# A change to a kernel

A Trainium2 kernel in Tile for eight cores. Each change is traced through the code before it is run; then its result is given, and at the end why.

## The inputs

From the reference program:

~~~python
D_MODEL = 1024
BATCH = 1
SEQ = 512
DEPTH = 1
SSD_EXPAND = 2
D_INNER = SSD_EXPAND * D_MODEL
SSD_HEAD_DIM = 64
SSD_HEADS = D_INNER // SSD_HEAD_DIM
SSD_GROUPS = 8
D_STATE = 128
SSD_CONV = 4
SSD_CHUNK = 128
SSD_CONV_DIM = D_INNER + 2 * SSD_GROUPS * D_STATE
SSD_NORM_GROUP = D_INNER // SSD_GROUPS
ATTN_WINDOWS = (128, 512, 2048)
ATTN_DILATIONS = (1, 4, 16)
ATTN_N_GROUPS = 3
ATTN_HEADS_PER_GROUP = 8
ATTN_HEAD_DIM = 64
ATTN_BLOCK = 128
ATTN_WIDTH = ATTN_N_GROUPS * ATTN_HEADS_PER_GROUP * ATTN_HEAD_DIM
ATTN_OUT = ATTN_HEADS_PER_GROUP * ATTN_HEAD_DIM
D_FF = 2816
FFN_CONV = 3
EPS = 1e-6
IN_WIDTHS = (D_INNER, SSD_CONV_DIM, SSD_HEADS, ATTN_WIDTH, ATTN_WIDTH, ATTN_WIDTH, D_MODEL, D_MODEL)
IN_SPLITS = tuple(sum(IN_WIDTHS[:i + 1]) for i in range(len(IN_WIDTHS) - 1))
D_IN_PROJ = sum(IN_WIDTHS)
kernel_name = 'hybrid_ssd_dilated_attn_block'
~~~

The reference program's inputs, by name, type and shape, before any split over the cores:

~~~text
x: bfloat16 [1, 512, 1024]
norm1_g: bfloat16 [1, 1024]
w_in: bfloat16 [1, 1024, 12832]
ssd_conv_w: bfloat16 [1, 4, 4096]
ssd_conv_b: bfloat16 [1, 4096]
dt_bias: bfloat16 [1, 32]
a_log: bfloat16 [1, 32]
d_skip: bfloat16 [1, 32]
ssd_norm_g: bfloat16 [1, 2048]
w_ssd_proj: bfloat16 [1, 2048, 1024]
q_norm_g: bfloat16 [1, 64]
k_norm_g: bfloat16 [1, 64]
w_attn_proj: bfloat16 [1, 512, 1024]
w_out: bfloat16 [1, 1024, 1024]
norm2_g: bfloat16 [1, 1024]
w_up: bfloat16 [1, 1024, 5632]
ffn_conv_w: bfloat16 [1, 3, 5632]
ffn_conv_b: bfloat16 [1, 5632]
w_down: bfloat16 [1, 2816, 1024]
~~~

## The kernel

This version passes the check below. Parts that the changes do not touch are left out, as marked.

~~~python
from concourse import mybir
import concourse.bass as bass
A = mybir.AluOpType
AF = mybir.ActivationFunctionType
AX = mybir.AxisListType
BF = mybir.dt.bfloat16
F32 = mybir.dt.float32
FH = mybir.dt.float16
G = [list(range(8))]
NEG = -1e30
EPS = 1e-6
LNEXP, EXPTANH = "natural_log_exp_and_others", "exp_and_others"
Z0, XS0, B0, C0, DT0 = 0, 2048, 4096, 5120, 6144
Q0, K0, V0, GS0, GA0 = 6176, 7712, 9248, 10784, 11808
def input_shard_spec():
    return {}
def kernel(tc, ins, outs):
    nc = tc.nc
    out = outs[0]
    w_in = ins["w_in"]
    with (
        tc.sbuf_pool(name="const", bufs=1) as cp,
# ... lines 23 to 27 left out
    ):
        _n = [0]
        def bank(shape=(128, 512), dt=F32):
            _n[0] += 1
            return pp.tile(list(shape), dt, name=f"bk{_n[0]}", tag="bk")
        def dbank(shape=(128, 1024), dt=F32):
            _n[0] += 1
            return pd.tile(list(shape), dt, name=f"db{_n[0]}", tag="db")
        ident = cp.tile([128, 128], BF, name="ident")
        identh = cp.tile([128, 128], FH, name="identh")
        ones = cp.tile([128, 128], BF, name="ones")
        onesh = cp.tile([128, 128], FH, name="onesh")
        blk = cp.tile([128, 128], BF, name="blk")
        tri = cp.tile([128, 128], BF, name="tri")
        ntri = cp.tile([128, 128], BF, name="ntri")
        maskL = cp.tile([128, 128], BF, name="maskL")
        mask7 = cp.tile([128, 7, 128], BF, name="mask7")
        maskb = cp.tile([128, 256], BF, name="maskb")
        vr1 = cp.tile([10, 128], BF, name="vr1")
        vrow = cp.tile([30, 128], BF, name="vrow")
        vrow2 = cp.tile([24, 128], BF, name="vrow2")
        vc1 = cp.tile([128, 11], F32, name="vc1")
        vcol = cp.tile([128, 30], F32, name="vcol")
        fcol = cp.tile([128, 24], F32, name="fcol")
        xoT = cp.tile([128, 8, 64], F32, name="xoT")
        epst = cp.tile([128, 1], F32, name="epst")
        wssd = wb.tile([128, 16, 1024], BF, name="wssd")
        wat = wb.tile([64, 8, 1024], BF, name="wat")
        wout = wb.tile([128, 8, 1024], BF, name="wout")
        wup = wb.tile([128, 8, 2, 352], BF, name="wup")
        gsr = cp.tile([128, 8, 64], BF, name="gsr")
        gar = cp.tile([128, 8, 64], BF, name="gar")
        yar = cp.tile([64, 8, 64], BF, name="yar")
        ys0 = cp.tile([128, 8, 64], BF, name="ys0")
        ys1 = cp.tile([128, 8, 64], BF, name="ys1")
        R_QK = 8
        R_CW, R_CB, R_NG, R_G2, R_FW, R_FB = 0, 16, 20, 22, 0, 18
        xt = wp.tile([128, 4, 1024], BF, name="xt", tag="t_xt")
        hT = wp.tile([128, 8, 512], FH, name="hT", tag="t_hT")
        wqk = wp.tile([128, 8, 6, 64], BF, name="wqk", tag="t_wqk")
        wxs = wp.tile([128, 8, 256], BF, name="wxs", tag="t_wxs")
        wBC = wp.tile([128, 2, 8, 128], BF, name="wBC", tag="t_wBC")
        wv = wp.tile([128, 8, 3, 64], BF, name="wv", tag="t_wv")
        wz = wp.tile([128, 8, 256], BF, name="wz", tag="t_wz")
        wg = wp.tile([128, 2, 8, 128], BF, name="wg", tag="t_wg")
        xo = wp.tile([64, 1024], BF, name="xo", tag="t_xo")
        junk = [wp.tile([128, 1024], BF, name=f"junk{i}", tag=f"t_j{i}") for i in range(2)]
        xns = [wp.tile([128, 1024], FH, name=f"xn{i}", tag=f"t_xn{i}") for i in range(2)]
        with tc.sbuf_pool(name="pa", bufs=1) as pa, tc.sbuf_pool(name="pa2", bufs=2) as pa2:
            gp = nc.gpsimd
            def sel(t, cmp, base, chan, step, n, fill):
                gp.affine_select(out=t, in_=t, pattern=[[step, n]], compare_op=cmp, fill=fill, base=base, channel_multiplier=chan)
            for c in range(4):
# ... lines 81 to 94 left out
            hb = pa.tile([128, 3, 4], BF, name="hb")
            cw, cb = ins["ssd_conv_w"], ins["ssd_conv_b"]
            fw, fb = ins["ffn_conv_w"], ins["ffn_conv_b"]
            def rows(dst_row, n, src):
                gp.dma_start(out=vrow[dst_row:dst_row + n, :], in_=src)
            for i, nm in enumerate(("dt_bias", "a_log", "d_skip")):
# ... lines 101 to 106 left out
            rows(R_G2, 8, ins["norm2_g"][0, :].rearrange("(k p) -> k p", p=128))
            def wl(dst, base, mul, n):
                nc.sync.dma_start(out=dst, in_=w_in[0, :, bass.ds(pid * mul + base, n)].rearrange("(k p) n -> p k n", p=128))
            wdt = pa.tile([128, 8, 4], BF, name="wdt")
# ... lines 111 to 143 left out
            Qt = [pa.tile([128, 512], FH, name=f"Qt{g}") for g in range(3)]
            K01 = pa.tile([128, 512], FH, name="K01")
            K2 = pa.tile([128, 512], FH, name="K2")
            nc.vector.memset(Qt[0][64:128, :], 0.0)
            nc.vector.memset(Qt[1][0:64, :], 0.0)
            nc.vector.memset(Qt[2][64:128, :], 0.0)
            nc.vector.memset(K2[64:128, :], 0.0)
            uc = {j: pa.tile([128, 515], FH, name=f"uc{j}") for j in (2, 3)}
            for j in uc:
                nc.vector.memset(uc[j][:, 0:3], 0.0)
            gp.memset(mask7[:], 0.0)
            gp.memset(maskb[:], 0.0)
            sel(maskb[:, 0:128], A.is_ge, 0, 1, -1, 128, NEG)
            sel(maskb[:, 128:256], A.is_ge, 0, 1, -1, 128, NEG)
            for i in range(7):
                lo, hi = ((0, 31) if i < 3 else (0, 32) if i == 3 else (1, 32))
                sel(mask7[:, i, :], A.is_ge, -lo, 1, -1, 128, NEG)
                sel(mask7[:, i, :], A.is_ge, hi, -1, 1, 128, NEG)
            def col(r, lo=0, hi=128):
                return vcol[lo:hi, r:r + 1]
            def fcl(r, lo=0, hi=128):
                return fcol[lo:hi, r:r + 1]
            nc.scalar.preload_act_table_set(LNEXP)
            def warm(n, lhsT, rhs):
                wp_ = bank()
                for i in range(n):
                    nc.tensor.matmul(wp_[:].rearrange("p (a b) -> p a b", b=rhs.shape[-1]), lhsT=lhsT, rhs=rhs, start=True, stop=True)
            warm(6, ident[:], ident[:].unsqueeze(1).to_broadcast([128, 4, 128]))
            xT = [dbank((128, 4, 512), FH), dbank((128, 4, 512), FH)]
            sss = [pa.tile([128, 2], F32, name=f"ss{c}") for c in range(4)]
            for c in range(4):
# ... lines 175 to 179 left out
                for c2 in done:
                    ss = sss[c2]
                    nc.scalar.activation(ss[:, 1:2], ss[:, 0:1], AF.Ln, bias=epst[:], scale=1.0 / 1024)
                    rs = pa2.tile([128, 1], F32, name="rs")
# ... lines 184 to 194 left out
            for k in range(8):
                if k % 4 < 2:
                    nc.vector.tensor_scalar(out=hT[:, k, :], in0=xT[k // 4][:, k % 4, :], scalar1=vc1[:, k:k + 1], scalar2=None, op0=A.mult)
                else:
                    nc.scalar.activation(hT[:, k, :], xT[k // 4][:, k % 4, :], AF.Copy, scale=vc1[:, k:k + 1])
            def proj(lhs):
                p = bank()
                for k in range(8):
                    nc.tensor.matmul(p[:], lhsT=lhs(k), rhs=hT[:, k, :], start=k == 0, stop=k == 7)
                return p
            hbf = pa.tile([128, 3, 4], F32, name="hbf")
            dcol = pa.tile([128, 2], F32, name="dcol")
            ea = pa.tile([128, 4], F32, name="ea")
            dx = pa.tile([128, 4, 4], F32, name="dx")
            du = pa.tile([128, 4, 4], F32, name="du")
            dl = pa.tile([128, 4, 4], F32, name="dl")
            dts = pa.tile([128, 4, 4], F32, name="dts")
            apos = pa.tile([128, 4, 4], F32, name="apos")
            ahi = pa.tile([128, 4, 4], BF, name="ahi")
            alo = pa.tile([128, 4, 4], BF, name="alo")
            dtps = []
            def dt_mm():
                dtp = bank()
                for c in range(4):
                    for k in range(8):
                        nc.tensor.matmul(dtp[:, c * 4:c * 4 + 4], lhsT=hT[:, k, c * 128:(c + 1) * 128], rhs=wdt[:, k, :], start=k == 0, stop=k == 7)
                dtps.append(dtp)
            def dt_ew():
# ... lines 223 to 232 left out
                nc.vector.scalar_tensor_tensor(out=dts[:], in0=dx[:], scalar=0.0, in1=dl[:], op0=A.max, op1=A.add)
                nc.vector.tensor_tensor(out=apos[:], in0=dts[:], in1=ea[:].unsqueeze(1).to_broadcast([128, 4, 4]), op=A.mult)
                nc.vector.tensor_copy(ahi[:], apos[:])
                nc.vector.tensor_tensor(out=alo[:], in0=apos[:], in1=ahi[:], op=A.subtract)
            nat = lambda ap: ap.rearrange("p (l r) -> p l r", r=4)
            res = lambda ap: ap.rearrange("p (r l) -> p l r", r=4)
            def qk_a(t):
                p = proj(lambda k: wqk[:, k, 2 * t:2 * t + 2, :].rearrange("p a b -> p (a b)"))
                sq = pa2.tile([128, 512], BF, name="sq")
                nc.scalar.activation(sq[:], p[:], AF.Square)
                sp = bank()
                nc.tensor.matmul(sp[:], lhsT=blk[:], rhs=sq[:], start=True, stop=True)
                return p, sp
            def qk_b(t, p, sp):
                lnv = pa2.tile([128, 512], F32, name="lnv")
                nc.scalar.activation(lnv[:], sp[:], AF.Ln, bias=epst[:], scale=1.0 / 64)
                rsq = lnv
                nc.scalar.activation(rsq[:], lnv[:], AF.Exp, scale=-0.5)
                dsts = (((0, 64, Qt[0], 0), (64, 128, Qt[1], 64)), ((0, 128, K01, 0),), ((0, 64, Qt[2], 0), (64, 128, K2, 0)))[t]
                for lo, hi, d, o in dsts:
                    nc.vector.scalar_tensor_tensor(
                        out=res(d[o:o + hi - lo, :]), in0=nat(p[lo:hi, :]), scalar=vc1[lo:hi, R_QK + t:R_QK + t + 1],
                        in1=nat(rsq[lo:hi, :]), op0=A.mult, op1=A.mult,
                    )
            acs = pa.tile([128, 4, 4], F32, name="acs")
            def ssd_cum():
                acsp = bank()
                nc.tensor.matmul(acsp[:, 0:16], lhsT=tri[:], rhs=ahi[:].rearrange("p c h -> p (c h)"), start=True, stop=False)
                nc.tensor.matmul(acsp[:, 0:16], lhsT=tri[:], rhs=alo[:].rearrange("p c h -> p (c h)"), start=False, stop=True)
                nc.vector.tensor_copy(acs[:].rearrange("p c h -> p (c h)"), acsp[:, 0:16])
            btot = pa.tile([128, 4, 4], F32, name="btot")
            Eb = [pa.tile([128, 2, 384], BF, name=f"E{hp}") for hp in range(2)]
            Lb = pa.tile([128, 4, 512], BF, name="Lb")
            def ssd_decay(hp):
                bc = dbank((128, 2, 512))
                for h2 in range(2):
                    h = 2 * hp + h2
                    for c in range(4):
                        cs = slice(c * 128, (c + 1) * 128)
                        nc.tensor.matmul(bc[:, h2, cs], lhsT=ahi[:, c, h:h + 1].to_broadcast([128, 128]), rhs=ntri[:], start=c == 0, stop=False, skip_group_check=True)
                        nc.tensor.matmul(bc[:, h2, cs], lhsT=alo[:, c, h:h + 1].to_broadcast([128, 128]), rhs=ntri[:], start=False, stop=c == 3, skip_group_check=True)
                nc.vector.tensor_copy(btot[:, :, 2 * hp:2 * hp + 2].rearrange("p c h -> p h c"), bc[:].rearrange("p h (c l) -> p h c l", c=4)[:, :, :, 127])
                nc.scalar.activation(Eb[hp][:], bc[:, :, 128:], AF.Exp)
                return bc
            def ssd_L(hp, bc):
                for h2 in range(2):
                    h = 2 * hp + h2
                    o = bc[:, h2, :].rearrange("p (c l) -> p c l", c=4)
                    nc.tensor.matmul(o, lhsT=tri[:], rhs=ahi[:, :, h:h + 1].to_broadcast([128, 4, 128]), start=False, stop=False, skip_group_check=True)
                    nc.tensor.matmul(o, lhsT=tri[:], rhs=alo[:, :, h:h + 1].to_broadcast([128, 4, 128]), start=False, stop=False, skip_group_check=True)
                    nc.tensor.matmul(o, lhsT=ident[:], rhs=maskL[:].unsqueeze(1).to_broadcast([128, 4, 128]), start=False, stop=True, skip_group_check=True)
                nc.scalar.activation(Lb[:, 2 * hp:2 * hp + 2, :], bc[:], AF.Exp)
            xbc = [pa.tile([128, 512], BF, name=f"xbc{j}") for j in range(4)]
            xsT, BT, CT = xbc[0:2], xbc[2], xbc[3]
            def conv_a(j):
                p = proj(lambda k: wxs[:, k, 128 * j:128 * j + 128])
                acc = pa2.tile([128, 512], F32, name="acc")
                cwc = R_CW + 4 * j
                nc.scalar.activation(acc[:], p[:], AF.Identity, bias=col(R_CB + j), scale=col(cwc + 3))
                for i in range(1, 4):
                    nc.vector.scalar_tensor_tensor(out=acc[:, i:], in0=p[:, 0:512 - i], scalar=col(cwc + 3 - i), in1=acc[:, i:], op0=A.mult, op1=A.add)
                return acc
            diag = pa.tile([128, 2, 5, 128], FH, name="diag")
            def conv_diag():
                for j in (2, 3):
                    for i in range(5):
                        gp.tensor_scalar(out=diag[:, j - 2, i, :], in0=identh[:], scalar1=col(R_CB + j if i == 4 else R_CW + 4 * j + i), scalar2=None, op0=A.mult)
            def conv_u(j):
                p = proj(lambda k: wBC[:, j - 2, k, :])
                nc.scalar.copy(uc[j][:, 3:515], p[:])
                pc = bank()
                for i in range(4):
                    nc.tensor.matmul(pc[:], lhsT=diag[:, j - 2, i, :], rhs=uc[j][:, i:i + 512], start=i == 0, stop=False)
                nc.tensor.matmul(pc[:].rearrange("p (a b) -> p a b", a=4), lhsT=diag[:, j - 2, 4, :], rhs=onesh[:].unsqueeze(1).to_broadcast([128, 4, 128]), start=False, stop=True)
                return pc
            def conv_b(j, acc):
                th = pa2.tile([128, 512], F32, name="th")
                nc.scalar.activation(th[:], acc[:], AF.Tanh)
                nc.vector.scalar_tensor_tensor(out=xbc[j][:], in0=th[:], scalar=1.0, in1=acc[:], op0=A.add, op1=A.mult)
            vs = pa.tile([128, 4, 192], BF, name="vs")
            def v_proj(hh):
                p = bank()
                for r2 in range(2):
                    r = 2 * hh + r2
                    for k in range(8):
                        nc.tensor.matmul(p[:, r2 * 192:r2 * 192 + 192], lhsT=hT[:, k, :].rearrange("p (l r) -> p r l", r=4)[:, r, :],
                                         rhs=wv[:, k, :, :].rearrange("p a b -> p (a b)"), start=k == 0, stop=k == 7)
                nc.scalar.copy(vs[:, 2 * hh:2 * hh + 2, :].rearrange("p a b -> p (a b)"), p[:, 0:384])
            CBT = pa.tile([128, 512], BF, name="CBT")
            X = pa.tile([128, 16, 64], BF, name="X")
            Bs = pa.tile([128, 3, 128], BF, name="Bs")
            CTd = [pa.tile([128, 384], BF, name=f"ctd{h}") for h in range(4)]
            prev = [None]
            def ssd_X():
                xtp = bank((128, 4, 256), BF)
                for c in range(4):
                    cs = slice(c * 128, (c + 1) * 128)
                    for j in range(2):
                        nc.tensor.transpose(xtp[:, c, j * 128:(j + 1) * 128], xsT[j][:, cs], ident[:])
                nc.vector.tensor_tensor(out=X[:], in0=xtp[:].rearrange("p c (h d) -> p (c h) d", h=4), in1=dts[:].rearrange("p c h -> p (c h)").unsqueeze(2).to_broadcast([128, 16, 64]), op=A.mult)
            def ssd_B():
                btp = bank((128, 4, 128), BF)
                for c in range(3):
                    nc.tensor.transpose(btp[:, c, :], BT[:, c * 128:(c + 1) * 128], ident[:])
                nc.scalar.copy(Bs[:], btp[:, 0:3, :])
            def ssd_CB():
                cbp = bank()
                for c in range(4):
                    cs = slice(c * 128, (c + 1) * 128)
                    nc.tensor.matmul(cbp[:, cs], lhsT=BT[:, cs], rhs=CT[:, cs], start=True, stop=True)
                nc.scalar.copy(CBT[:], cbp[:])
                for h in range(4):
                    gp.tensor_tensor(out=CTd[h][:], in0=CT[:, 128:], in1=Eb[h // 2][:, h % 2, :], op=A.mult)
                for h in range(4):
                    nc.vector.tensor_tensor(out=Lb[:, h, :], in0=Lb[:, h, :], in1=CBT[:], op=A.mult)
            dec = pa.tile([128, 4, 4], F32, name="dec")
            cdec = pa.tile([128, 4, 4], F32, name="cdec")
            def ssd_dec():
                nc.vector.tensor_tensor(out=dec[:], in0=btot[:], in1=acs[:], op=A.add)
                nc.scalar.activation(dec[:], dec[:], AF.Exp)
                nc.scalar.activation(cdec[:], btot[:], AF.Exp)
            def ssd_states():
                Xd = pa.tile([128, 12, 64], BF, name="Xd")
                nc.vector.tensor_tensor(out=Xd[:], in0=X[:, 0:12, :], in1=dec[:, 0:3, :].rearrange("p c h -> p (c h)").unsqueeze(2).to_broadcast([128, 12, 64]), op=A.mult)
                stp = [bank(), bank()]
                for c in range(3):
                    nc.tensor.matmul(stp[c // 2][:, (c % 2) * 256:(c % 2) * 256 + 256], lhsT=Bs[:, c, :], rhs=Xd[:, 4 * c:4 * c + 4, :].rearrange("p h d -> p (h d)"), start=True, stop=True)
                Pf = None
                for c in range(1, 4):
                    src = stp[(c - 1) // 2][:, ((c - 1) % 2) * 256:((c - 1) % 2) * 256 + 256]
                    P = pa.tile([128, 256], BF, name=f"P{c}")
                    if c == 1:
                        nc.vector.tensor_copy(P[:], src)
                    else:
                        pm = pa.tile([128, 4, 64], F32, name=f"pm{c}")
                        nc.vector.tensor_tensor(out=pm[:], in0=Pf.rearrange("p (h d) -> p h d", h=4), in1=cdec[:, c - 1, :].unsqueeze(2).to_broadcast([128, 4, 64]), op=A.mult)
                        Pn = pa.tile([128, 256], F32, name=f"Pf{c}")
                        nc.vector.tensor_tensor(out=Pn[:], in0=pm[:].rearrange("p h d -> p (h d)"), in1=src, op=A.add)
                        gp.tensor_copy(P[:], Pn[:])
                        src = Pn[:]
                    Pf = src
                    prev.append(P)
            def ssd_y(j):
                yp = bank()
                for c in range(4):
                    cs = slice(c * 128, (c + 1) * 128)
                    for h2 in range(2):
                        h = 2 * j + h2
                        o = yp[64 * h2:64 * h2 + 64, cs]
                        nc.tensor.matmul(o, lhsT=X[:, 4 * c + h, :], rhs=Lb[:, h, cs], start=True, stop=c == 0)
                        if c:
                            nc.tensor.matmul(o, lhsT=prev[c][:, h * 64:h * 64 + 64], rhs=CTd[h][:, (c - 1) * 128:c * 128], start=False, stop=True)
                return yp
            sz = [pa.tile([128, 512], BF, name=f"sz{j}") for j in range(2)]
            gates = [pa.tile([128, 512], BF, name=f"gt{j}") for j in range(2)]
            def z_proj(j):
                p = proj(lambda k: wz[:, k, j * 128:(j + 1) * 128])
                th = pa2.tile([128, 512], F32, name="th")
                nc.scalar.activation(th[:], p[:], AF.Tanh, scale=0.5)
                nc.vector.scalar_tensor_tensor(out=sz[j][:], in0=th[:], scalar=1.0, in1=p[:], op0=A.add, op1=A.mult)
            def g_proj(j):
                p = proj(lambda k: wg[:, j, k, :])
                th = pa2.tile([128, 512], BF, name="thg")
                nc.scalar.activation(th[:], p[:], AF.Tanh, scale=0.5)
                nc.vector.tensor_scalar(out=gates[j][:], in0=th[:], scalar1=0.5, scalar2=0.5, op0=A.mult, op1=A.add)
            yaT = pa.tile([64, 512], BF, name="yaT")
            def att_s(r):
                rsl = slice(r * 128, (r + 1) * 128)
                sc = dbank()
                nc.tensor.matmul(sc[:, 0:512], lhsT=Qt[0][:, rsl], rhs=K01[:], start=True, stop=False)
                nc.tensor.matmul(sc[:, 0:512], lhsT=ident[:], rhs=mask7[:, 3 - r:7 - r, :].rearrange("p a b -> p (a b)"), start=False, stop=True)
                nc.tensor.matmul(sc[:, 512:640], lhsT=Qt[1][:, rsl], rhs=K01[:, rsl], start=True, stop=False, skip_group_check=True)
                nc.tensor.matmul(sc[:, 640:768], lhsT=Qt[2][:, rsl], rhs=K2[:, rsl], start=False, stop=False, skip_group_check=True)
                nc.tensor.matmul(sc[:, 512:768], lhsT=ident[:], rhs=maskb[:], start=False, stop=True, skip_group_check=True)
                nm = pa2.tile([128, 1], F32, name="nm")
                nc.vector.tensor_reduce(out=nm[:], in_=sc[:, 0:768], axis=AX.X, op=A.max, negate=True)
                return sc, nm
            def att_e(r, sc, nm):
                pr = pa2.tile([128, 768], BF, name="pr")
                den = pa2.tile([128, 1], F32, name="den")
                nc.scalar.activation(pr[:], sc[:, 0:768], AF.Exp, bias=nm[:], accum_out=den[:])
                rden = pa2.tile([128, 1], F32, name="rden")
                nc.vector.reciprocal(rden[:], den[:])
                dg = pa2.tile([128, 128], BF, name="dg")
                nc.vector.tensor_scalar(out=dg[:], in0=ident[:], scalar1=rden[:, 0:1], scalar2=None, op0=A.mult)
                return pr, dg
            def att_o(r, pr, dg):
                ptp = dbank()
                for i in range(6):
                    nc.tensor.matmul(ptp[:, i * 128:(i + 1) * 128], lhsT=pr[:, i * 128:(i + 1) * 128], rhs=dg[:], start=True, stop=True)
                pT = pa2.tile([128, 768], BF, name="pT")
                nc.scalar.copy(pT[:, 0:512], ptp[:, 0:512])
                nc.vector.tensor_copy(pT[:, 512:768], ptp[:, 512:768])
                o = ptp[0:64, 768:896]
                for i in range(6):
                    kr, g = (i, 0) if i < 4 else (r, i - 3)
                    nc.tensor.matmul(o, lhsT=vs[:, kr, g * 64:g * 64 + 64], rhs=pT[:, i * 128:(i + 1) * 128], start=i == 0, stop=i == 5)
                nc.vector.tensor_copy(yaT[:].rearrange("p (l r) -> p r l", r=4)[:, r, :], o)
            def ssd_gate(yT):
                y2, sqs = [], []
                for j in range(2):
                    yg = pa2.tile([128, 512], BF, name="yg", tag="thg")
                    nc.vector.scalar_tensor_tensor(out=yg[:], in0=xsT[j][:], scalar=dcol[:, j:j + 1], in1=yT[j][:], op0=A.mult, op1=A.add)
                    y = pa.tile([128, 512], BF, name=f"y2{j}")
                    nc.vector.tensor_tensor(out=y[:], in0=yg[:], in1=sz[j][:], op=A.mult)
                    s = pa2.tile([128, 512], BF, name="sqy", tag="sq")
                    nc.scalar.activation(s[:], y[:], AF.Square)
                    y2.append(y)
                    sqs.append(s)
                return y2, sqs
            def ssd_norm(y2, sqs):
                sp = bank()
                for j in range(2):
                    nc.tensor.matmul(sp[:], lhsT=ones[:], rhs=sqs[j][:], start=j == 0, stop=j == 1)
                lnv = pa2.tile([128, 512], F32, name="lnv")
                nc.scalar.activation(lnv[:], sp[:], AF.Ln, bias=epst[:], scale=0.25 / 256)
                rsq = lnv
                nc.scalar.activation(rsq[:], lnv[:], AF.Exp, scale=-0.5)
                yn = []
                for j in range(2):
                    y = pa.tile([128, 512], BF, name=f"yn{j}")
                    nc.vector.scalar_tensor_tensor(out=y[:], in0=y2[j][:], scalar=col(R_NG + j), in1=rsq[:], op0=A.mult, op1=A.mult)
                    yn.append(y)
                return yn
# ... lines 457 to 484 left out
            m4 = pa.tile([128, 32, 4], BF, name="m4")
# ... lines 486 to 488 left out
            m4s = pa.tile([128, 128], F32, name="m4s")
            nc.vector.tensor_scalar(out=m4s[:], in0=m4p[:, 0:128], scalar1=-1.0, scalar2=-NEG, op0=A.add, op1=A.mult)
            nc.vector.tensor_tensor(out=maskb[:, 128:256], in0=maskb[:, 128:256], in1=m4s[:], op=A.min)
            nc.scalar.preload_act_table_set(EXPTANH)
# ... lines 493 to 502 left out
            z_proj(0)
# ... lines 504 to 509 left out
            z_proj(1)
# ... lines 511 to 513 left out
            g_proj(0)
            pd_[2] = att_e(2, *sc[2])
            yT = [ssd_y(0), ssd_y(1)]
            att_o(1, *pd_[1])
            sc[3] = att_s(3)
            g_proj(1)
            nc.scalar.preload_act_table_set(LNEXP)
            pd_[3] = att_e(3, *sc[3])
            gn = ssd_gate(yT)
            att_o(2, *pd_[2])
            yn = ssd_norm(*gn)
            att_o(3, *pd_[3])
# ... lines 526 to 536 left out
            for tag, n in (("t_xt", 4), ("t_j0", 1), ("t_j1", 1), ("t_xn0", 1), ("t_xn1", 1), ("t_wqk", 3), ("t_wxs", 2), ("t_wBC", 2), ("t_xo", 1), ("t_wv", 1), ("t_wz", 2)):
                first = 24 - len(chunks)
                wt = wp.tile([128, n, 1024], BF, name=f"wd{first}", tag=tag)
# ... lines 540 to 551 left out
            with tc.collective(replica_groups=G, shared_outs=[gsr[:], gar[:], yar[:], ys0[:], ys1[:]], sems=5) as cc:
                for sem, dst, src in zip(cc.sems, (gsr, gar, ys0, ys1, yar), (gates[0], gates[1], yn[0], yn[1], yaT)):
                    n = cc.remote_dma_broadcast_einops(dst[:], src[:], remote_sem=sem, rearrange="R p (S f) -> S p R f")
                    cc.wait_inc(sem, n, acquire=[dst[:]])
        with tc.sbuf_pool(name="pc", bufs=1, reuse_waits="tile") as pc, tc.sbuf_pool(name="pc2", bufs=2, reuse_waits="tile") as pc2:
            pat = bank((128, 8, 64))
            for m in range(8):
                for k in range(8):
                    nc.tensor.matmul(pat[:, m, :], lhsT=wat[:, k, m * 128:(m + 1) * 128], rhs=yar[:, k, :], start=k == 0, stop=k == 7)
            wdl = pc.tile([96, 5, 1024], BF, name="wdl")
            nc.sync.dma_start(out=wdl[:], in_=ins["w_down"][0, :, :].rearrange("(r q) n -> q r n", q=352)[256:352, 3:8, :])
            for r in range(3, 8):
                wdc[2, r] = wdl[:, r - 3, :]
            ma = pc.tile([128, 8, 64], F32, name="ma")
            nc.vector.tensor_tensor(out=ma[:], in0=pat[:], in1=gar[:], op=A.mult)
            pss = [bank((128, 4, 64)), bank((128, 4, 64))]
            ms = pc.tile([128, 8, 64], F32, name="ms")
            mg = pc.tile([128, 8, 64], BF, name="mg")
            for m in range(8):
                for j in range(2):
                    for k in range(8):
                        nc.tensor.matmul(pss[m // 4][:, m % 4, :], lhsT=wssd[:, 2 * k + j, m * 128:(m + 1) * 128], rhs=(ys0, ys1)[j][:, k, :], start=j == 0 and k == 0, stop=j == 1 and k == 7)
                if m % 4 == 3:
                    mh = slice(m - 3, m + 1)
                    nc.vector.tensor_tensor(out=ms[:, mh, :], in0=pss[m // 4][:], in1=gsr[:, mh, :], op=A.mult)
                    nc.vector.tensor_tensor(out=mg[:, mh, :], in0=ma[:, mh, :], in1=ms[:, mh, :], op=A.add)
# ... lines 578 to 582 left out
            x1T = pc.tile([128, 8, 64], F32, name="x1T")
            x1g = pc.tile([128, 8, 64], F32, name="x1g")
            sqx = pc.tile([128, 8, 64], BF, name="sqx")
            x1b = pc.tile([128, 8, 64], BF, name="x1b")
# ... lines 587 to 594 left out
            lnx = pc.tile([128, 64], F32, name="lnx")
            nc.scalar.activation(lnx[:], sp[:], AF.Ln, bias=epst[:], scale=1.0 / 1024)
            rsx = pc.tile([128, 64], F32, name="rsx")
            nc.scalar.activation(rsx[:], lnx[:], AF.Exp, scale=-0.5)
            h2 = [pc.tile([128, 2, 64], BF, name=f"h2{i}") for i in range(4)]
            h2r = [pc.tile([128, 8, 2, 64], BF, name=f"h2r{i}") for i in range(4)]
# ... lines 601 to 603 left out
            with tc.collective(replica_groups=G, shared_outs=[t[:] for t in h2r], sems=4) as cc:
                for i in range(4):
                    n = cc.remote_dma_broadcast_einops(h2r[i][:], h2[i][:], remote_sem=cc.sems[i], repeat="R p k f -> S p R k f")
                    cc.wait_inc(cc.sems[i], n, acquire=[h2r[i][:]])
            nc.scalar.preload_act_table_set(EXPTANH)
            fo = [bank((128, 256)), bank((128, 256))]
# ... lines 610 to 612 left out
            ar = [pc.tile([96 if t == 2 else 128, 8, 64], BF, name=f"ar{t}") for t in range(3)]
            acts = []
            for t in range(3):
# ... lines 616 to 622 left out
                for hf in range(2):
                    p = ups[hf]
                    acc = pc2.tile([128, 512], F32, name=f"facc{hf}")
                    fwc = R_FW + 3 * (3 * hf + t)
                    nc.scalar.activation(acc[0:n, :], p[0:n, :], AF.Identity, bias=fcl(R_FB + 3 * hf + t, 0, n), scale=fcl(fwc + 2, 0, n))
                    for i in range(1, 3):
                        nc.vector.scalar_tensor_tensor(out=acc[0:n, i:], in0=p[0:n, 0:512 - i], scalar=fcl(fwc + 2 - i, 0, n), in1=acc[0:n, i:], op0=A.mult, op1=A.add)
                    cv.append(acc)
                th = pc2.tile([128, 512], F32, name="fth")
                nc.scalar.activation(th[0:n, :], cv[0][0:n, :], AF.Tanh)
                sg = pc2.tile([128, 512], F32, name="fsg")
                nc.vector.scalar_tensor_tensor(out=sg[0:n, :], in0=th[0:n, :], scalar=1.0, in1=cv[0][0:n, :], op0=A.add, op1=A.mult)
                a = pc.tile([n, 512], BF, name=f"act{t}")
                nc.vector.tensor_tensor(out=a[:], in0=sg[0:n, :], in1=cv[1][0:n, :], op=A.mult)
                acts.append(a)
            with tc.collective(replica_groups=G, shared_outs=[t[:] for t in ar], sems=3) as cc:
                for t in range(3):
                    n = cc.remote_dma_broadcast_einops(ar[t][:], acts[t][:], remote_sem=cc.sems[t], rearrange="R p (S f) -> S p R f")
                    cc.wait_inc(cc.sems[t], n, acquire=[ar[t][:]])
            fob = [pc.tile([128, 256], BF, name=f"fob{c}") for c in range(2)]
            fall = [pc.tile([128, 8, 256], BF, name=f"fall{c}") for c in range(2)]
# ... lines 644 to 652 left out
            with tc.collective(replica_groups=G, shared_outs=[t[:] for t in fall], sems=2) as cc:
                for c in range(2):
                    n = cc.remote_dma_broadcast_einops(fall[c][:], fob[c][:], remote_sem=cc.sems[c], repeat="R p f -> S p R f")
                    cc.wait_inc(cc.sems[c], n, acquire=[fall[c][:]])
            for c in range(2):
                for q in range(2):
# ... lines 659 to 661 left out
~~~

## The check

Each version is built for the chip and then run in the instruction-level simulator with its race detector on. The run must end, and the outputs must be finite and agree with the reference within bounds. A version can fail by a data race, a semaphore race, a deadlock, NaN or inf, wrong values, a read of memory that it has not written, or a refusal by the build. The simulator fills memory that was never written with NaN and refuses most reads of bytes that still belong to an earlier tile. Tile gives a tile its slot at its first write; tiles of one tag take their slots in the order in which the code first writes them, while other ready work may be reordered; a deadlock over slots is found when the kernel is built.

## Change 1, to the kernel above

~~~diff
--- before.py
+++ after.py
@@ -38,11 +38,10 @@
         ones = cp.tile([128, 128], BF, name="ones")
         onesh = cp.tile([128, 128], FH, name="onesh")
         blk = cp.tile([128, 128], BF, name="blk")
-        tri = cp.tile([128, 128], BF, name="tri")
-        ntri = cp.tile([128, 128], BF, name="ntri")
+        tri = cp.tile([128, 128], FH, name="tri")
+        ntri = cp.tile([128, 128], FH, name="ntri")
         maskL = cp.tile([128, 128], BF, name="maskL")
-        mask7 = cp.tile([128, 7, 128], BF, name="mask7")
-        maskb = cp.tile([128, 256], BF, name="maskb")
+        maskr = cp.tile([128, 4, 768], BF, name="maskr")
         vr1 = cp.tile([10, 128], BF, name="vr1")
         vrow = cp.tile([30, 128], BF, name="vrow")
         vrow2 = cp.tile([24, 128], BF, name="vrow2")
@@ -142,8 +141,8 @@
             nc.vector.memset(vrow2[:], 0.0)
             nc.vector.tensor_scalar(out=ntri[:], in0=tri[:], scalar1=-1.0, scalar2=None, op0=A.mult)
             Qt = [pa.tile([128, 512], FH, name=f"Qt{g}") for g in range(3)]
-            K01 = pa.tile([128, 512], FH, name="K01")
-            K2 = pa.tile([128, 512], FH, name="K2")
+            K01 = pa.tile([128, 512], FH, name="K01", tag="kg0")
+            K2 = pa.tile([128, 512], FH, name="K2", tag="kg1")
             nc.vector.memset(Qt[0][64:128, :], 0.0)
             nc.vector.memset(Qt[1][0:64, :], 0.0)
             nc.vector.memset(Qt[2][64:128, :], 0.0)
@@ -151,14 +150,6 @@
             uc = {j: pa.tile([128, 515], FH, name=f"uc{j}") for j in (2, 3)}
             for j in uc:
                 nc.vector.memset(uc[j][:, 0:3], 0.0)
-            gp.memset(mask7[:], 0.0)
-            gp.memset(maskb[:], 0.0)
-            sel(maskb[:, 0:128], A.is_ge, 0, 1, -1, 128, NEG)
-            sel(maskb[:, 128:256], A.is_ge, 0, 1, -1, 128, NEG)
-            for i in range(7):
-                lo, hi = ((0, 31) if i < 3 else (0, 32) if i == 3 else (1, 32))
-                sel(mask7[:, i, :], A.is_ge, -lo, 1, -1, 128, NEG)
-                sel(mask7[:, i, :], A.is_ge, hi, -1, 1, 128, NEG)
             def col(r, lo=0, hi=128):
                 return vcol[lo:hi, r:r + 1]
             def fcl(r, lo=0, hi=128):
@@ -197,6 +188,16 @@
                     nc.vector.tensor_scalar(out=hT[:, k, :], in0=xT[k // 4][:, k % 4, :], scalar1=vc1[:, k:k + 1], scalar2=None, op0=A.mult)
                 else:
                     nc.scalar.activation(hT[:, k, :], xT[k // 4][:, k % 4, :], AF.Copy, scale=vc1[:, k:k + 1])
+            mask7 = wp.tile([128, 7, 128], BF, name="mask7", tag="t_j0")
+            maskb = wp.tile([128, 256], BF, name="maskb", tag="t_j1")
+            gp.memset(mask7[:], 0.0)
+            gp.memset(maskb[:], 0.0)
+            sel(maskb[:, 0:128], A.is_ge, 0, 1, -1, 128, NEG)
+            sel(maskb[:, 128:256], A.is_ge, 0, 1, -1, 128, NEG)
+            for i in range(7):
+                lo, hi = ((0, 31) if i < 3 else (0, 32) if i == 3 else (1, 32))
+                sel(mask7[:, i, :], A.is_ge, -lo, 1, -1, 128, NEG)
+                sel(mask7[:, i, :], A.is_ge, hi, -1, 1, 128, NEG)
             def proj(lhs):
                 p = bank()
                 for k in range(8):
@@ -210,8 +211,7 @@
             dl = pa.tile([128, 4, 4], F32, name="dl")
             dts = pa.tile([128, 4, 4], F32, name="dts")
             apos = pa.tile([128, 4, 4], F32, name="apos")
-            ahi = pa.tile([128, 4, 4], BF, name="ahi")
-            alo = pa.tile([128, 4, 4], BF, name="alo")
+            ahi = pa.tile([128, 4, 4], FH, name="ahi")
             dtps = []
             def dt_mm():
                 dtp = bank()
@@ -232,8 +232,7 @@
                 nc.scalar.activation(dl[:], du[:], AF.Ln, bias=1.0)
                 nc.vector.scalar_tensor_tensor(out=dts[:], in0=dx[:], scalar=0.0, in1=dl[:], op0=A.max, op1=A.add)
                 nc.vector.tensor_tensor(out=apos[:], in0=dts[:], in1=ea[:].unsqueeze(1).to_broadcast([128, 4, 4]), op=A.mult)
-                nc.vector.tensor_copy(ahi[:], apos[:])
-                nc.vector.tensor_tensor(out=alo[:], in0=apos[:], in1=ahi[:], op=A.subtract)
+                nc.vector.tensor_scalar(out=ahi[:], in0=apos[:], scalar1=60000.0, scalar2=None, op0=A.min)
             nat = lambda ap: ap.rearrange("p (l r) -> p l r", r=4)
             res = lambda ap: ap.rearrange("p (r l) -> p l r", r=4)
             def qk_a(t):
@@ -257,8 +256,7 @@
             acs = pa.tile([128, 4, 4], F32, name="acs")
             def ssd_cum():
                 acsp = bank()
-                nc.tensor.matmul(acsp[:, 0:16], lhsT=tri[:], rhs=ahi[:].rearrange("p c h -> p (c h)"), start=True, stop=False)
-                nc.tensor.matmul(acsp[:, 0:16], lhsT=tri[:], rhs=alo[:].rearrange("p c h -> p (c h)"), start=False, stop=True)
+                nc.tensor.matmul(acsp[:, 0:16], lhsT=tri[:], rhs=ahi[:].rearrange("p c h -> p (c h)"), start=True, stop=True)
                 nc.vector.tensor_copy(acs[:].rearrange("p c h -> p (c h)"), acsp[:, 0:16])
             btot = pa.tile([128, 4, 4], F32, name="btot")
             Eb = [pa.tile([128, 2, 384], BF, name=f"E{hp}") for hp in range(2)]
@@ -269,8 +267,7 @@
                     h = 2 * hp + h2
                     for c in range(4):
                         cs = slice(c * 128, (c + 1) * 128)
-                        nc.tensor.matmul(bc[:, h2, cs], lhsT=ahi[:, c, h:h + 1].to_broadcast([128, 128]), rhs=ntri[:], start=c == 0, stop=False, skip_group_check=True)
-                        nc.tensor.matmul(bc[:, h2, cs], lhsT=alo[:, c, h:h + 1].to_broadcast([128, 128]), rhs=ntri[:], start=False, stop=c == 3, skip_group_check=True)
+                        nc.tensor.matmul(bc[:, h2, cs], lhsT=ahi[:, c, h:h + 1].to_broadcast([128, 128]), rhs=ntri[:], start=c == 0, stop=c == 3, skip_group_check=True)
                 nc.vector.tensor_copy(btot[:, :, 2 * hp:2 * hp + 2].rearrange("p c h -> p h c"), bc[:].rearrange("p h (c l) -> p h c l", c=4)[:, :, :, 127])
                 nc.scalar.activation(Eb[hp][:], bc[:, :, 128:], AF.Exp)
                 return bc
@@ -279,7 +276,6 @@
                     h = 2 * hp + h2
                     o = bc[:, h2, :].rearrange("p (c l) -> p c l", c=4)
                     nc.tensor.matmul(o, lhsT=tri[:], rhs=ahi[:, :, h:h + 1].to_broadcast([128, 4, 128]), start=False, stop=False, skip_group_check=True)
-                    nc.tensor.matmul(o, lhsT=tri[:], rhs=alo[:, :, h:h + 1].to_broadcast([128, 4, 128]), start=False, stop=False, skip_group_check=True)
                     nc.tensor.matmul(o, lhsT=ident[:], rhs=maskL[:].unsqueeze(1).to_broadcast([128, 4, 128]), start=False, stop=True, skip_group_check=True)
                 nc.scalar.activation(Lb[:, 2 * hp:2 * hp + 2, :], bc[:], AF.Exp)
             xbc = [pa.tile([128, 512], BF, name=f"xbc{j}") for j in range(4)]
@@ -321,7 +317,6 @@
             CBT = pa.tile([128, 512], BF, name="CBT")
             X = pa.tile([128, 16, 64], BF, name="X")
             Bs = pa.tile([128, 3, 128], BF, name="Bs")
-            CTd = [pa.tile([128, 384], BF, name=f"ctd{h}") for h in range(4)]
             prev = [None]
             def ssd_X():
                 xtp = bank((128, 4, 256), BF)
@@ -342,7 +337,7 @@
                     nc.tensor.matmul(cbp[:, cs], lhsT=BT[:, cs], rhs=CT[:, cs], start=True, stop=True)
                 nc.scalar.copy(CBT[:], cbp[:])
                 for h in range(4):
-                    gp.tensor_tensor(out=CTd[h][:], in0=CT[:, 128:], in1=Eb[h // 2][:, h % 2, :], op=A.mult)
+                    gp.tensor_tensor(out=Eb[h // 2][:, h % 2, :], in0=CT[:, 128:], in1=Eb[h // 2][:, h % 2, :], op=A.mult)
                 for h in range(4):
                     nc.vector.tensor_tensor(out=Lb[:, h, :], in0=Lb[:, h, :], in1=CBT[:], op=A.mult)
             dec = pa.tile([128, 4, 4], F32, name="dec")
@@ -381,10 +376,10 @@
                         o = yp[64 * h2:64 * h2 + 64, cs]
                         nc.tensor.matmul(o, lhsT=X[:, 4 * c + h, :], rhs=Lb[:, h, cs], start=True, stop=c == 0)
                         if c:
-                            nc.tensor.matmul(o, lhsT=prev[c][:, h * 64:h * 64 + 64], rhs=CTd[h][:, (c - 1) * 128:c * 128], start=False, stop=True)
+                            nc.tensor.matmul(o, lhsT=prev[c][:, h * 64:h * 64 + 64], rhs=Eb[h // 2][:, h % 2, (c - 1) * 128:c * 128], start=False, stop=True)
                 return yp
             sz = [pa.tile([128, 512], BF, name=f"sz{j}") for j in range(2)]
-            gates = [pa.tile([128, 512], BF, name=f"gt{j}") for j in range(2)]
+            gates = []
             def z_proj(j):
                 p = proj(lambda k: wz[:, k, j * 128:(j + 1) * 128])
                 th = pa2.tile([128, 512], F32, name="th")
@@ -394,23 +389,22 @@
                 p = proj(lambda k: wg[:, j, k, :])
                 th = pa2.tile([128, 512], BF, name="thg")
                 nc.scalar.activation(th[:], p[:], AF.Tanh, scale=0.5)
+                gates.append(pa.tile([128, 512], BF, name=f"gt{j}", tag=f"kg{j}"))
                 nc.vector.tensor_scalar(out=gates[j][:], in0=th[:], scalar1=0.5, scalar2=0.5, op0=A.mult, op1=A.add)
             yaT = pa.tile([64, 512], BF, name="yaT")
             def att_s(r):
                 rsl = slice(r * 128, (r + 1) * 128)
                 sc = dbank()
-                nc.tensor.matmul(sc[:, 0:512], lhsT=Qt[0][:, rsl], rhs=K01[:], start=True, stop=False)
-                nc.tensor.matmul(sc[:, 0:512], lhsT=ident[:], rhs=mask7[:, 3 - r:7 - r, :].rearrange("p a b -> p (a b)"), start=False, stop=True)
+                nc.tensor.matmul(sc[:, 0:512], lhsT=Qt[0][:, rsl], rhs=K01[:], start=True, stop=True)
                 nc.tensor.matmul(sc[:, 512:640], lhsT=Qt[1][:, rsl], rhs=K01[:, rsl], start=True, stop=False, skip_group_check=True)
-                nc.tensor.matmul(sc[:, 640:768], lhsT=Qt[2][:, rsl], rhs=K2[:, rsl], start=False, stop=False, skip_group_check=True)
-                nc.tensor.matmul(sc[:, 512:768], lhsT=ident[:], rhs=maskb[:], start=False, stop=True, skip_group_check=True)
+                nc.tensor.matmul(sc[:, 640:768], lhsT=Qt[2][:, rsl], rhs=K2[:, rsl], start=False, stop=True, skip_group_check=True)
                 nm = pa2.tile([128, 1], F32, name="nm")
-                nc.vector.tensor_reduce(out=nm[:], in_=sc[:, 0:768], axis=AX.X, op=A.max, negate=True)
+                nc.vector.tensor_tensor_reduce(out=sc[:, 0:768], in0=sc[:, 0:768], in1=maskr[:, r, :], scale=-1.0, scalar=3e38, op0=A.add, op1=A.min, accum_out=nm[:])
                 return sc, nm
             def att_e(r, sc, nm):
                 pr = pa2.tile([128, 768], BF, name="pr")
                 den = pa2.tile([128, 1], F32, name="den")
-                nc.scalar.activation(pr[:], sc[:, 0:768], AF.Exp, bias=nm[:], accum_out=den[:])
+                nc.scalar.activation(pr[:], sc[:, 0:768], AF.Exp, bias=nm[:], scale=-1.0, accum_out=den[:])
                 rden = pa2.tile([128, 1], F32, name="rden")
                 nc.vector.reciprocal(rden[:], den[:])
                 dg = pa2.tile([128, 128], BF, name="dg")
@@ -489,6 +483,9 @@
             m4s = pa.tile([128, 128], F32, name="m4s")
             nc.vector.tensor_scalar(out=m4s[:], in0=m4p[:, 0:128], scalar1=-1.0, scalar2=-NEG, op0=A.add, op1=A.mult)
             nc.vector.tensor_tensor(out=maskb[:, 128:256], in0=maskb[:, 128:256], in1=m4s[:], op=A.min)
+            for r in range(4):
+                nc.vector.tensor_copy(maskr[:, r, 0:512], mask7[:, 3 - r:7 - r, :].rearrange("p a b -> p (a b)"))
+                nc.vector.tensor_copy(maskr[:, r, 512:768], maskb[:])
             nc.scalar.preload_act_table_set(EXPTANH)
             sc, pd_ = [None] * 4, [None] * 4
             conv_b(0, a0)
@@ -500,29 +497,31 @@
             ssd_X()
             pd_[0] = att_e(0, *sc[0])
             sc[1] = att_s(1)
-            z_proj(0)
             conv_b(3, a3)
             ssd_B()
             pd_[1] = att_e(1, *sc[1])
             v_proj(0)
             ssd_CB()
             v_proj(1)
-            z_proj(1)
+            z_proj(0)
             ssd_states()
             att_o(0, *pd_[0])
             sc[2] = att_s(2)
-            g_proj(0)
+            z_proj(1)
+            yT = [ssd_y(0), ssd_y(1)]
             pd_[2] = att_e(2, *sc[2])
-            yT = [ssd_y(0), ssd_y(1)]
+            nc.scalar.preload_act_table_set(LNEXP)
+            gn = ssd_gate(yT)
             att_o(1, *pd_[1])
             sc[3] = att_s(3)
+            yn = ssd_norm(*gn)
+            pd_[3] = att_e(3, *sc[3])
+            att_o(2, *pd_[2])
+            att_o(3, *pd_[3])
+            nc.scalar.preload_act_table_set(EXPTANH)
+            g_proj(0)
             g_proj(1)
             nc.scalar.preload_act_table_set(LNEXP)
-            pd_[3] = att_e(3, *sc[3])
-            gn = ssd_gate(yT)
-            att_o(2, *pd_[2])
-            yn = ssd_norm(*gn)
-            att_o(3, *pd_[3])
             vp2 = bank((128, 24), BF)
             nc.tensor.transpose(vp2[:], vrow2[:], ident[0:24, 0:24])
             nc.vector.tensor_copy(fcol[:], vp2[:])
@@ -550,31 +549,32 @@
                     nc.sync.dma_start(out=wt[0:q, i:i + m, :], in_=ins["w_down"][0, :, :].rearrange("(r q) n -> q r n", q=352)[128 * t:128 * t + q, r:r + m, :])
                     i += m
             with tc.collective(replica_groups=G, shared_outs=[gsr[:], gar[:], yar[:], ys0[:], ys1[:]], sems=5) as cc:
-                for sem, dst, src in zip(cc.sems, (gsr, gar, ys0, ys1, yar), (gates[0], gates[1], yn[0], yn[1], yaT)):
+                for sem, dst, src in zip(cc.sems, (ys0, ys1, yar, gsr, gar), (yn[0], yn[1], yaT, gates[0], gates[1])):
                     n = cc.remote_dma_broadcast_einops(dst[:], src[:], remote_sem=sem, rearrange="R p (S f) -> S p R f")
                     cc.wait_inc(sem, n, acquire=[dst[:]])
         with tc.sbuf_pool(name="pc", bufs=1, reuse_waits="tile") as pc, tc.sbuf_pool(name="pc2", bufs=2, reuse_waits="tile") as pc2:
-            pat = bank((128, 8, 64))
+            pss = bank((128, 8, 64))
+            for m in range(8):
+                for j in range(2):
+                    for k in range(8):
+                        nc.tensor.matmul(pss[:, m, :], lhsT=wssd[:, 2 * k + j, m * 128:(m + 1) * 128], rhs=(ys0, ys1)[j][:, k, :], start=j == 0 and k == 0, stop=j == 1 and k == 7)
+            ms = pc.tile([128, 8, 64], F32, name="ms")
+            nc.vector.tensor_tensor(out=ms[:], in0=pss[:], in1=gsr[:], op=A.mult)
+            pat = [bank((128, 4, 64)), bank((128, 4, 64))]
+            ma = pc.tile([128, 8, 64], F32, name="ma")
+            mg = pc.tile([128, 8, 64], BF, name="mg")
             for m in range(8):
                 for k in range(8):
-                    nc.tensor.matmul(pat[:, m, :], lhsT=wat[:, k, m * 128:(m + 1) * 128], rhs=yar[:, k, :], start=k == 0, stop=k == 7)
+                    nc.tensor.matmul(pat[m // 4][:, m % 4, :], lhsT=wat[:, k, m * 128:(m + 1) * 128], rhs=yar[:, k, :], start=k == 0, stop=k == 7)
+                if m % 4 == 3:
+                    mh = slice(m - 3, m + 1)
+                    nc.vector.tensor_tensor(out=ma[:, mh, :], in0=pat[m // 4][:], in1=gar[:, mh, :], op=A.mult)
+                    nc.vector.tensor_tensor(out=mg[:, mh, :], in0=ma[:, mh, :], in1=ms[:, mh, :], op=A.add)
             wdl = pc.tile([96, 5, 1024], BF, name="wdl")
+            nc.vector.tensor_copy(wdl[0:1, 0, 0:1], ms[0:1, 0, 0:1])
             nc.sync.dma_start(out=wdl[:], in_=ins["w_down"][0, :, :].rearrange("(r q) n -> q r n", q=352)[256:352, 3:8, :])
             for r in range(3, 8):
                 wdc[2, r] = wdl[:, r - 3, :]
-            ma = pc.tile([128, 8, 64], F32, name="ma")
-            nc.vector.tensor_tensor(out=ma[:], in0=pat[:], in1=gar[:], op=A.mult)
-            pss = [bank((128, 4, 64)), bank((128, 4, 64))]
-            ms = pc.tile([128, 8, 64], F32, name="ms")
-            mg = pc.tile([128, 8, 64], BF, name="mg")
-            for m in range(8):
-                for j in range(2):
-                    for k in range(8):
-                        nc.tensor.matmul(pss[m // 4][:, m % 4, :], lhsT=wssd[:, 2 * k + j, m * 128:(m + 1) * 128], rhs=(ys0, ys1)[j][:, k, :], start=j == 0 and k == 0, stop=j == 1 and k == 7)
-                if m % 4 == 3:
-                    mh = slice(m - 3, m + 1)
-                    nc.vector.tensor_tensor(out=ms[:, mh, :], in0=pss[m // 4][:], in1=gsr[:, mh, :], op=A.mult)
-                    nc.vector.tensor_tensor(out=mg[:, mh, :], in0=ma[:, mh, :], in1=ms[:, mh, :], op=A.add)
             po = [bank((128, 4, 64)), bank((128, 4, 64))]
             for kh in range(2):
                 for m in range(8):
@@ -601,6 +601,7 @@
             for i in range(4):
                 nc.vector.tensor_tensor(out=h2[i][:], in0=x1g[:, 2 * i:2 * i + 2, :], in1=rsx[:].unsqueeze(1).to_broadcast([128, 2, 64]), op=A.mult)
             nc.vector.tensor_copy(x1b[:], x1T[:])
+            warm(8, ident[:], sqx[:])
             with tc.collective(replica_groups=G, shared_outs=[t[:] for t in h2r], sems=4) as cc:
                 for i in range(4):
                     n = cc.remote_dma_broadcast_einops(h2r[i][:], h2[i][:], remote_sem=cc.sems[i], repeat="R p k f -> S p R k f")
@@ -625,13 +626,18 @@
                     acc = pc2.tile([128, 512], F32, name=f"facc{hf}")
                     fwc = R_FW + 3 * (3 * hf + t)
                     nc.scalar.activation(acc[0:n, :], p[0:n, :], AF.Identity, bias=fcl(R_FB + 3 * hf + t, 0, n), scale=fcl(fwc + 2, 0, n))
-                    for i in range(1, 3):
-                        nc.vector.scalar_tensor_tensor(out=acc[0:n, i:], in0=p[0:n, 0:512 - i], scalar=fcl(fwc + 2 - i, 0, n), in1=acc[0:n, i:], op0=A.mult, op1=A.add)
-                    cv.append(acc)
-                th = pc2.tile([128, 512], F32, name="fth")
-                nc.scalar.activation(th[0:n, :], cv[0][0:n, :], AF.Tanh)
-                sg = pc2.tile([128, 512], F32, name="fsg")
-                nc.vector.scalar_tensor_tensor(out=sg[0:n, :], in0=th[0:n, :], scalar=1.0, in1=cv[0][0:n, :], op0=A.add, op1=A.mult)
+                    nc.vector.scalar_tensor_tensor(out=acc[0:n, 1:], in0=p[0:n, 0:511], scalar=fcl(fwc + 1, 0, n), in1=acc[0:n, 1:], op0=A.mult, op1=A.add)
+                    dst = acc
+                    if hf == 1:
+                        dst = pc2.tile([128, 512], BF, name="fval")
+                        gp.tensor_copy(dst[0:n, 0:2], acc[0:n, 0:2])
+                    nc.vector.scalar_tensor_tensor(out=dst[0:n, 2:], in0=p[0:n, 0:510], scalar=fcl(fwc, 0, n), in1=acc[0:n, 2:], op0=A.mult, op1=A.add)
+                    cv.append(dst)
+                    if hf == 0:
+                        th = pc2.tile([128, 512], F32, name="fth")
+                        nc.scalar.activation(th[0:n, :], acc[0:n, :], AF.Tanh)
+                        sg = pc2.tile([128, 512], BF, name="fsg")
+                        nc.vector.scalar_tensor_tensor(out=sg[0:n, :], in0=th[0:n, :], scalar=1.0, in1=acc[0:n, :], op0=A.add, op1=A.mult)
                 a = pc.tile([n, 512], BF, name=f"act{t}")
                 nc.vector.tensor_tensor(out=a[:], in0=sg[0:n, :], in1=cv[1][0:n, :], op=A.mult)
                 acts.append(a)
~~~

### Trace

1. Inventory, in diff order.
- Constants: `tri` and `ntri` go BF to FH. `mask7` and `maskb` leave `cp`; `maskr` [128,4,768] BF enters it.
- `K01` and `K2` get tags `kg0` and `kg1`. The mask building moves after hT, into `wp` tags `t_j0` and `t_j1`.
- `alo` goes; `ahi` is FH, clipped at 60000. The `alo` matmuls leave ssd_cum, ssd_decay and ssd_L.
- `CTd` goes; Eb is multiplied in place. `gates` tiles are made in g_proj under `kg{j}`.
- att_s: the mask matmuls go and `tensor_tensor_reduce` writes sc and nm. att_e gets scale=-1.0. The maskr copies are added.
- The order of z_proj, ssd_y, ssd_gate, ssd_norm and g_proj changes, and so do the table preloads. The collective's zip order changes.
- pc: pss takes one bank first, pat takes two, and wdl gets a one-element write. `warm(8, ident, sqx)` is added. The FFN conv gets `fval`, BF `fsg` and a gpsimd copy.

2. Dtypes of the decay. Does an operand pair become illegal? `ahi` and `tri`/`ntri` are all FH; only the `maskL` matmul stays BF. Mixed 16-bit operands already run here: `wqk` is BF against `hT` FH. Where tri is filled is left out (lines 81 to 94); tri holds a small-integer pattern going by its use, exact in fp16.

3. Does one fp16 `ahi` lose too much? The relative error is at most 2^-11 per term. acs, btot, Eb and Lb all come from the same rounded `ahi`, so they stay consistent with each other: the diagonal of L still cancels to about zero. A cumulative sum near 4 is off by at most 0.002, so its exp moves about 0.2 %, less than BF Lb rounding of 2^-9 or so. Sums much larger give vanishing decays. The clip keeps inf out of the matmul. Values hold.

4. Written-bits in ssd_decay. Each h2 is one bank of 512 fp32. c=0 has start=True and clears that bank's bits, overwriting columns 0:128; c=1..3 find clear bits and overwrite, with c=3 stopping. Previously the `alo` matmul added onto each; now one write each is complete. ssd_L then adds with start=False onto set bits. This is the Trainium skill's PSUM page rule: without first_mm, add where set, overwrite where clear.

5. mask7 in `t_j0`: does it fit, and who is before and after it? junk0 is 2048 B, mask7 7*128*2=1792 B; maskb is 512 B in 2048 B. Tag order is junk0, mask7, wd. The wd loop comes after the maskr copies, the last readers of mask7 and maskb. gp.memset waits for junk's release; the junk accesses lie in left-out lines 175 to 179, before hT. Nothing printed makes junk depend on a later gpsimd instruction.

6. maskr contents. r=0 copies mask7[3:7], r=1 [2:6], r=3 [0:4]: 512 columns each, all within 7. maskb goes to 512:768 after the `min` with m4s. `sc, pd_ = ...` follows the copies, so every att_s reads written maskr.

7. att_s PSUM. Bank 0 takes one start=True matmul on 0:512. In bank 1, 512:640 starts and clears; 640:768 with start=False overwrites clear bits. All 768 columns are written before the vector reads them; 768:1024 is unread.

8. Is `tensor_tensor_reduce` legal and right? in0 is PSUM, in1 is SBUF maskr: one PSUM tensor input, as the skill's PSUM page demands. The output is fp32 into PSUM, a 4-byte write; out and in0 have the same pattern, so each element is read before it is replaced. Taking out = (in0+in1)*-1 and accum = min from 3e38, nm = min(-(s+mask)) = -max. att_e computes exp(-1*out + nm) = exp(s+mask-max). The sign is right, masked entries give exp(-1e30)=0, and the unmasked maximum gives 1. The printed operands fit this reading.

9. Eb in place. Each gpsimd call reads and writes `Eb[h//2][:, h%2, :]` at the same elements; four calls cover four disjoint halves. ssd_y indexes the same halves, (c-1)*128 up to 384. cdec and dec read btot, not Eb. No stale reader is printed.

10. kg tags. K01 and gt0 are both 1024 B. K01's last read is att_s(3); g_proj(0) follows it in code. gates[0] therefore waits on matmuls that depend on dbank sc3, whose predecessor sc2 is freed by att_e(2). None of these needs a gate. `gates.append` runs j=0 then 1, so gates[j] exists on use and before the collective.

11. Slot orders after reordering. The db order is o0, s2, o1, s3, o2, o3, as before. For tag thg: yg0, yg1, then thg for g_proj; yg0 is freed by the multiply into y2, whose sz[j] both exist by z_proj(0) and z_proj(1). yT's two banks are held until ssd_gate; between them only att work, on db, intervenes. ssd_norm's sp then takes a bank. prev is filled by ssd_states before ssd_y. No cycle is found.

12. Tables. z_proj(1) Tanh precedes LNEXP; ssd_norm uses Ln and Exp; g_proj's Tanhs come after EXPTANH; LNEXP returns. att_e's Exp is in both.

13. Space, in bytes. cp: 8*256 + 6144 + 768 + about 320 + 2048 + 5120 = 16448; wb 32768+16384+16384+11264 = 76800; wp 52224. Together 145472 of about 212992. pa before the change, printed tiles, about 47650, now about 42500; pa2 is 23296. So the first phase is about 211260, some 1300 less than before (cp +3840, pa -5152). In the second phase pc is 46592 and pc2 16384 (fsg saves 2048, fval costs 2048): about 208450, leaving about 4500. The pc phase grows by 3840; the printed sum fits.

14. Collective. Each sem pairs with one dst and its wait; all cores run the same zip, so sems[0] means ys0 everywhere. Every destination has its acquire before use.

15. pc. pss (128,8,64) is 2048 B, one bank; the eight m groups run one after another, each complete before the next start clears bits. pat's halves hold four groups each. ms is read in mh slices after being written whole.

16. wdl. The vector write of one element, then the DMA over all 96x5x1024, overlap, so the DMA is ordered after the vector write and hence after wdl's slot wait. The element is overwritten by real weights before use.

17. warm: rhs.shape[-1]=64, wp_ becomes [128,8,64], matching sqx; 512 columns. sqx was already an operand of the norm, in left-out lines before rsx. The bank is never read.

18. FFN. Tap 1: p[0:511] with fwc+1 onto 1:. Tap 0: p[0:510] with fwc into dst[2:]. For hf=1 columns 0:2 of fval come from gpsimd after tap 1; SBUF on both sides, as gpsimd requires. Columns 0:2 and 2:512 cover all of fval. `a` multiplies sg by cv[1], now the BF fval; sg uses acc for hf=0, complete. Rounding to BF before a BF product adds about 2^-9.

19. Weighing. The riskiest new access is the in-place `tensor_tensor_reduce` on sc; it closes by in1=maskr being SBUF and `scale=-1.0` in att_e. Residual risk lies in pc space and left-out lines. No printed line leads to a failure; a pass is the forecast.

Verdict before the run: it passes the check (chance of passing: 80 in 100).

### Result

The version passed the check.

## Why change 1 passed

A near version deadlocked:

~~~text
concourse.bass_interp.DeadlockException: Deadlock detected!
Tile junk1_147 (needed by I-311, InstTensorScalarPtr from kernel.py::179) is waiting for a slot of tag 't_j1' of pool 'wp' (bufs=1); all of that tag's slots are held by maskb_233.
Tile wd0_969 (needed by I-970, InstDMACopy from kernel.py::549) is waiting for a slot of tag 't_xt' of pool 'wp' (bufs=1); all of that tag's slots are held by xt_137.
Tile wd4_971 (needed by I-972, InstDMACopy from kernel.py::549) is waiting for a slot of tag 't_j0' of pool 'wp' (bufs=1); all of that tag's slots are held by junk0_146.
[cut]
~~~

From that version to this one:

~~~diff
--- before.py
+++ after.py
@@ -151,14 +151,4 @@
             for j in uc:
                 nc.vector.memset(uc[j][:, 0:3], 0.0)
-            mask7 = wp.tile([128, 7, 128], BF, name="mask7", tag="t_j0")
-            maskb = wp.tile([128, 256], BF, name="maskb", tag="t_j1")
-            gp.memset(mask7[:], 0.0)
-            gp.memset(maskb[:], 0.0)
-            sel(maskb[:, 0:128], A.is_ge, 0, 1, -1, 128, NEG)
-            sel(maskb[:, 128:256], A.is_ge, 0, 1, -1, 128, NEG)
-            for i in range(7):
-                lo, hi = ((0, 31) if i < 3 else (0, 32) if i == 3 else (1, 32))
-                sel(mask7[:, i, :], A.is_ge, -lo, 1, -1, 128, NEG)
-                sel(mask7[:, i, :], A.is_ge, hi, -1, 1, 128, NEG)
             def col(r, lo=0, hi=128):
                 return vcol[lo:hi, r:r + 1]
@@ -199,4 +189,14 @@
                 else:
                     nc.scalar.activation(hT[:, k, :], xT[k // 4][:, k % 4, :], AF.Copy, scale=vc1[:, k:k + 1])
+            mask7 = wp.tile([128, 7, 128], BF, name="mask7", tag="t_j0")
+            maskb = wp.tile([128, 256], BF, name="maskb", tag="t_j1")
+            gp.memset(mask7[:], 0.0)
+            gp.memset(maskb[:], 0.0)
+            sel(maskb[:, 0:128], A.is_ge, 0, 1, -1, 128, NEG)
+            sel(maskb[:, 128:256], A.is_ge, 0, 1, -1, 128, NEG)
+            for i in range(7):
+                lo, hi = ((0, 31) if i < 3 else (0, 32) if i == 3 else (1, 32))
+                sel(mask7[:, i, :], A.is_ge, -lo, 1, -1, 128, NEG)
+                sel(mask7[:, i, :], A.is_ge, hi, -1, 1, 128, NEG)
             def proj(lhs):
                 p = bank()
~~~

The riskiest place is the sharing of `t_j0` and `t_j1`, `bufs=1`, between `junk` and the masks. The deciding rule comes from the check's text and the message: a tile takes its slot at its first write, tiles of one tag in the code's order of first writes, and a tile waits while another tile of its tag holds the only slot. Tile gives a slot back only after the tile's last access.

In the near version `gp.memset(maskb[:], 0.0)` stood before the loop over c that writes `junk`. `maskb` took the only `t_j1` slot, and the message names that pair: `junk1_147`, needed by I-311, waits while `maskb_233` holds. `maskb` stays live until the `maskr` copies, after `op=A.min` with `m4s`. That chain runs through `m4p`, whose lines are left out; likely it needs work behind the stalled normalisation, so neither tile could move on. The waits of `wd0_969` and `wd4_971` are likely consequences: `xt_137` and `junk0_146` were never released.

The passing version differs only in placing the two tiles, memsets and `sel` calls after the hT loop. Now `junk1` is first written before `maskb`, and its release depends on no mask. The masks end with the `maskr` copies, which precede the wd loop, so the tag order is junk, mask, wd.

On a chip. No chip run of this version is shown, and a pass in the simulator leaves that open.

The trace in hindsight. The forecast was right. Step 5 decided it: "Tag order is junk0, mask7, wd", with `maskb` likewise after `junk1`. It rested on left-out lines for the `junk` accesses; the message confirms one `junk1` write, I-311. Step 19 ranked the `tensor_tensor_reduce` riskiest, but the near run broke at step 5's place.

Step 3 is false in "less than BF Lb rounding of 2^-9": bf16 rounding reaches 2^-8, and 4 × 2^-11 equals 2^-9 rather than being less. Its "at most 2^-11 per term" also holds only for normal fp16 values; below 2^-14 the error is absolute, at most 2^-25, which is too small to matter in these sums. Step 18's "adds about 2^-9" should likewise read up to 2^-8, for each of the two rounded factors, `fsg` and `fval`. None of this alters the verdict.

Steps 2 (fill of `tri`) and 17 (earlier use of `sqx`) leaned on left-out lines; the pass settles that the space fits and the sign reading of step 8 holds in the simulator.

To carry over. When a long-lived tile is moved onto the single-slot tag of a scratch tile, compare the first writes in code order: whichever of the two is written first must be releasable without the other and without work behind it, and the newcomer's last reader must not depend on the tag's next tile or on work behind that.
